# A change to a kernel

A Trainium2 kernel in raw Bass. Each change is traced through the code before it is run; then its result is given, and at the end why.

## The inputs

From the reference program:

~~~python
D_MODEL = 1024
BATCH = 1
SEQ = 512
DEPTH = 2
GRID_W = 64
CTX_LEN = 256
CONV_DIM = 512
CONV_K = 31
ML_HEADS = 4
ML_HEAD_DIM = 128
ML_DIM = ML_HEADS * ML_HEAD_DIM
ML_CHUNK = 128
MLA_HEADS = 8
QK_NOPE = 64
QK_ROPE = 32
V_HEAD = 64
Q_LORA = 768
KV_LORA = 256
ROPE_THETA = 10000.0
ROPE_FREQ = QK_ROPE // 4
MLA_SCALE = (QK_NOPE + QK_ROPE) ** -0.5
Q_BLOCK = 128
D_FF = 4 * D_MODEL
N_BRANCH = 3
LN_EPS = 1e-5
COLS = (2 * CONV_DIM, 3 * ML_DIM, ML_DIM, 4 * ML_HEADS, Q_LORA, KV_LORA, QK_ROPE, N_BRANCH * D_MODEL)
IN_SPLITS = tuple(int(s) for s in np.cumsum(COLS)[:-1])
N_IN = int(sum(COLS))
OFF_GIF = COLS[0] + COLS[1] + COLS[2]
DEPTH_2 = 1
PLE_DIM = 256
D_MIX = D_MODEL
W_GRP = D_MIX // 4
N_HEADS_GRP = 4
HEAD_DIM = W_GRP // N_HEADS_GRP
GMLP_CHUNK = 128
RGLRU_CONV = 4
RGLRU_C = 8.0
HGRN_CHUNK = 64
POOL_WINDOWS = (2, 4, 8, 16)
D_FF_2 = 2816
FFN_CONV = 3
EPS = 1e-6
COLS_A = 2 * W_GRP
COLS_B = 2 * W_GRP
COLS_C = 4 * W_GRP
COLS_D = W_GRP
OFF_B = COLS_A
def setup_inputs(seed=0):
    out = dict(first_inputs(seed))
    for name, value in second_inputs(seed + 1).items():
        if name != "x":
            out[name + "_2"] = value
    return out
def setup_inputs(seed=0):
    import zlib
    import numpy as np
    out = dict(_drawn_inputs(seed))
    spreads = {}
    factors = {'ctx': 6.951,
     'c_ctx': 6.052,
     'b_mod': 5.621,
     'b_dw': 8.0,
     'conv_norm_g': 8.0,
     'conv_norm_b': 8.0,
     'mlstm_norm_g': 8.0,
     'q_norm_g': 8.0,
     'w_uq': 8.0,
     'kv_norm_g': 8.0,
     'w_ukv': 3.712,
     'w_mla_out': 3.668,
     'b_out': 8.0,
     'b1': 8.0,
     'b2': 8.0,
     'norm1_g_2': 3.866,
     'a_ln_g_2': 128.163,
     'a_ln_b_2': 125.559,
     'b_ba_2': 154.335,
     'b_bx_2': 58.915,
     'c_norm_g_2': 86.627,
     'norm2_g_2': 13.272,
     'ffn_conv_b_2': 13.236,
     'norm3_g_2': 200.0,
     'final_g_2': 24.188,
     'a_bs_2': 17.13,
     'b_conv_b_2': 20.849,
     'd_scale_2': 13.355,
     'p_2': 8.0,
     'w_pe_2': 8.0,
     'w_pg_2': 8.0}
    for name, (base, spread) in spreads.items():
        noise = np.random.default_rng([zlib.crc32(name.encode()), seed]).standard_normal(out[name].shape)
        drawn = base * np.exp(spread * noise) if base else spread * noise
        out[name] = jnp.asarray(drawn.astype(out[name].dtype))
    for name, factor in factors.items():
        out[name] = (out[name] * factor).astype(out[name].dtype)
    return out
~~~

## The kernel

This version passes the check below. Parts that the changes do not touch are left out, as marked.

~~~python
from contextlib import ExitStack
import numpy as np
import concourse.bass as bass
from concourse import mybir
F32 = mybir.dt.float32
F32R = mybir.dt.float32r
I32 = mybir.dt.int32
ALU = mybir.AluOpType
ACT = mybir.ActivationFunctionType
AX = mybir.AxisListType
P = 128
D = 1024
KT = D // P
TX, TC = 512, 256
T = TX + TC
# ... lines 16 to 19 left out
CONV_DIM, CONV_K = 512, 31
PAD = CONV_K // 2
ML_HEADS, DH = 4, 128
MLA_HEADS, NOPE, ROPE, VH = 8, 64, 32, 64
# ... lines 24 to 33 left out
SLOTS = 4
GROUP = P
SLOT = KT * GROUP
MOD_FIRST = 16
MOD_HEAD = [[(0, n) for n in range(MOD_FIRST, 48)] + [(1, n) for n in range(MOD_FIRST)], [(1, n) for n in range(MOD_FIRST, 48)]]
LEAD = 2
# ... lines 40 to 43 left out
        self.sem, self.before = sem, 0
    def at(self, k):
        return self.before + k
# ... lines 47 to 49 left out
    def __init__(self, name, first, groups, loads, body, split, split_first, looped, kts=None):
        self.kts = kts or [KT] * body
        self.name, self.first, self.groups, self.loads, self.body = name, first, groups, loads, body
        self.looped = looped
        self.split, self.split_first = split, split_first
# ... lines 55 to 61 left out
def constants():
# ... lines 63 to 75 left out
    for d in range(ROPE):
        axis, half, k = d // (2 * f), d // f % 2, d % f
        ang = where[axis] * inv[k]
        src = d + f if half == 0 else d - f
# ... lines 80 to 139 left out
def plan_weights(core, a):
    runs, core.runs = [], {}
    def add(name, groups, loads, body=4, split=True, looped=True, kts=None):
        before = runs[-1] if runs else None
        run = Run(name, before.first + before.groups if runs else 0, groups, loads, body,
                  [split] * body if isinstance(split, bool) else split,
                  before.split_first + before.split_total if runs else 0,
                  looped and groups // body >= 3 and split in (True, False), kts)
        runs.append(run)
        core.runs[name] = run
# ... lines 150 to 160 left out
    for l in range(DEPTH):
# ... lines 162 to 175 left out
        def heads(slot, i, q, l=l, uq=tiled(a["w_uq"][l]), ukv=tiled(a["w_ukv"][l])):
# ... lines 177 to 180 left out
            if kind == "kv":
                dst = slot.rearrange("p (j h c) -> p j h c", j=2, c=NOPE)
                src = ukv[:, n, :].rearrange("p (h j c) -> p j h c", j=2, c=NOPE)
# ... lines 184 to 208 left out
    core.run_list = runs
    core.n_groups = runs[-1].first + runs[-1].groups
def load_weights(core, sp, upto):
    for run in core.run_list:
# ... lines 213 to 239 left out
    core.loaded = max(core.loaded, min(upto, core.n_groups))
# ... lines 241 to 247 left out
def split_count(run, i, q):
    return run.split_first + run.split_before(q) + 1 + i * sum(run.split)
def split_slot(run, q):
    return (run.split_first + run.split_before(q)) % LEAD
def high_part(core, act, run, i, q):
    slot = landed(core, act, run, i, q)
    order = [x for x in range(run.body) if run.split[x]]
    at = order.index(q) - LEAD
    if isinstance(i, int) and i == 0 and at < 0:
        split = [r.first + g for r in core.run_list for g in range(r.groups) if r.split[g % r.body]]
        at = split.index(run.first + q) - LEAD
        if at >= 0:
            act.wait_ge(core.weights_used.sem, split[at] + 1)
    else:
        act.wait_ge(core.weights_used.sem, group_done(core, run, i - (at < 0), order[at]))
    n = run.kts[q] * P
    act.activation(core.ring_high[:, split_slot(run, q), 0:n], core.ring[:, slot, 0:n], ACT.Copy).then_inc(core.high_ready.sem, 1)
def low_part(core, pool, run, i, q):
# ... lines 266 to 272 stand in the diff
        n = run.groups // run.body
        ahead_of = made if r == 0 else 0
        order = [x for x in range(run.body) if run.split[x]]
        unrolled = 1 if ahead_of else 0
        for q in order[ahead_of:] if unrolled else []:
            low_part(core, pool, run, 0, q)
# ... lines 279 to 287 left out
def first_low_parts(core, pool, run):
    order = [x for x in range(run.body) if run.split[x]]
    for q in order[:LEAD]:
        low_part(core, pool, run, 0, q)
def bodies(eng, n, before=0):
# ... lines 293 to 298 left out
def ahead(core, act, run, i, q, last):
    order = [x for x in range(run.body) if run.split[x]]
    at = order.index(q) + LEAD
# ... lines 302 to 305 left out
def first_high_parts(core, act, run):
    order = [x for x in range(run.body) if run.split[x]]
    for q in order[:LEAD]:
        high_part(core, act, run, 0, q)
def group_done(core, run, i, q):
    return run.first + q + 1 + run.body * i
def bank(core, b, width):
    return core.ps[:, b * 512:b * 512 + width]
def gemm(core, f, width=T):
    return bank(core, 2 * f, width)
def product(core, pe, run, i, q, use, f, high, low, kts=KT, width=T, first=True, last=True, m=P, ready=None, cuts=None, between=None, late=0, ks=None, done=True):
# ... lines 317 to 321 left out
    cuts = cuts or [(a, b, a) for a, b in parts(width)]
# ... lines 323 to 328 left out
        for a, b, at in cuts:
# ... lines 330 to 333 left out
        for a, b, at in cuts:
# ... lines 335 to 349 left out
def paired_products(core, pe, run, q, uses, f, high, low, width, ready, kts=KT):
# ... lines 351 to 384 left out
def view(core, at, n, width=T):
    return core.arena[:, at:at + n * width].rearrange("p (f t) -> p f t", t=width)
A_QT, A_KT, A_VA, A_SIGO = 0, 3072, 6144, 9240
# ... lines 388 to 390 left out
PADX, PADC = TX + 2 * PAD, TC + 2 * PAD
PADS = PADX + PADC
A_MLA = A_QT
SPARE = 4 * PADS
# ... lines 395 to 405 left out
def col(core, name, k=0, n=1):
    return core.vec[:, core.cols[name] + k:core.cols[name] + k + n]
SHARE = 3
def setup_stage(core, a):
    nc, run = core.nc, core.runs["mod0"]
# ... lines 411 to 461 left out
        for j, src in enumerate((a["c"].rearrange("o (r p) -> (o r) p", p=P), a["c_ctx"].rearrange("(r p) -> r p", p=P))):
# ... lines 463 to 532 left out
    for at in (8, 32):
# ... lines 534 to 540 left out
        self.core, self.high, self.low = core, high, low
        self.made, self.high_made, self.ready = core.flag("features_made"), core.flag("features_high_made"), core.flag("features_ready")
        self.pool_ready = core.flag("features_ready_from_pool")
# ... lines 544 to 548 left out
        ready = self.pool_ready if eng is self.core.nc.gpsimd else self.ready
# ... lines 550 to 559 left out
    def wait(self, eng, k):
        eng.wait_ge(self.ready.sem, self.ready.at(k + 1))
# ... lines 562 to 574 left out
class Modulated(Features):
# ... lines 576 to 579 left out
        self.spans = [(j, a, b) for j, (a, b) in enumerate(((0, TX), (TX, T))) if a < w]
        self.made_by_act = self.core.flag("features_made_by_act")
    def make_high(self, act, free=None):
# ... lines 583 to 595 left out
    def make_low(self, dve, free=None):
# ... lines 597 to 608 left out
    def low_part(self, dve, k):
        by_act = sum(x < k for x in ACT_TILES)
        if k in ACT_TILES:
            dve.wait_ge(self.made_by_act.sem, self.made_by_act.at(by_act + 1))
        else:
            dve.wait_ge(self.made.sem, self.made.at(k + 1 - by_act))
        dve.wait_ge(self.high_made.sem, self.high_made.at(k + 1))
        dve.tensor_tensor(self.low[:, k, 0:self.w], self.tmp[:, k % 2, 0:self.w], self.high[:, k, 0:self.w].bitcast(F32),
                          ALU.subtract).then_inc(self.ready.sem, 1)
# ... lines 618 to 641 left out
def project_stage(core, l, seam=None):
    nc, both = core.nc, l == 0
    wx = T if both else TX
    runs = {n: core.runs[f"{n}{l}"] for n in ("conv", "cq", "ckv", "small", "o", "qkv")}
    sig_ready, val_ready = core.flag("gate_sigmoid_ready"), core.flag("conv_input_ready")
# ... lines 647 to 650 left out
    logged, rstd_step, scaled = core.flag("low_rank_logged"), core.flag("low_rank_rstd_step"), core.flag("low_rank_scaled")
# ... lines 652 to 657 left out
    used, free = core.weights_used, core.tile_free
    pads = core.conv[:, PADS:5 * PADS].rearrange("p (f t) -> p f t", t=PADS)
    conv = conv_view(core)
    qt, kt, sigo = view(core, A_QT, 4), view(core, A_KT, 4), view(core, A_SIGO, 4)
    cq, ckv, gif = ranks_view(core, R_CQ, 6), ranks_view(core, R_CKV, 2), ranks_view(core, R_GIF, 1)
    sig, tmp = view(core, A_SIGO, 2), view(core, A_SIGO + 2 * T, 2)
# ... lines 664 to 671 left out
    spans = [(0, TX, 0), (TX, T, PADX)][:2 if both else 1]
    order = [(name, g) for name in runs for g in range(runs[name].groups)]
    width = {"conv": wx, "o": wx, "cq": wx, "ckv": T, "small": T}
    def tokens(name, g):
        return (wx if g < 4 else T) if name == "qkv" else width[name]
    def group(name, g):
        return runs[name], g // 4, g % 4
    block = core.block
    @block.sync
    def _(sp):
        if seam is not None:
            sp.wait_ge(used.sem, core.runs[f"conv{l}"].first)
        sp.dma_start(core.rope, core.rope_input).then_inc(core.rope_loaded.sem, 16)
        prefetch(core, sp, f"qkv{l}")
# ... lines 686 to 692 stand in the diff
            nc.gpsimd.memset(pads[:, :, a:b], 0.0).then_inc(pads_clear.sem, 1)
        low_parts(core, pool, runs["conv"], made=LEAD)
        nc.gpsimd.memset(rows[gates.both], 0.0).then_inc(cleared.sem, 1)
        nc.gpsimd.memset(core.gates[gates.both, 0:T + 32], 0.0).then_inc(cleared.sem, 1)
# ... lines 697 to 703 stand in the diff
                nc.gpsimd.tensor_tensor(logsig, below, logsig, ALU.subtract).then_inc(log_ready.sem, 1)
    @block.tensor
    def _(pe):
        high, low = core.u.operands()
        ready = lambda k: core.u.wait(pe, k)
        for n, (name, g) in enumerate(order):
            if seam is None or n > 1:
                product(core, pe, *group(name, g), n // 2, n % 2, high, low, width=tokens(name, g),
                        m=QH if name == "small" else P, ready=ready if n == 0 else None)
            elif n == 0:
# ... lines 714 to 745 left out
            elif (name, g) == ("qkv", 7):
# ... lines 747 to 752 left out
                        mm = pe.matmul(fades[d][:, h * 6:(h + 1) * 6], core.misc[gates.rd[d], h * P:(h + 1) * P],
                                       gates.mrow[gates.rd[d], 6:12], start=True, stop=True)
# ... lines 755 to 760 stand in the diff
        else:
            high_part(core, act, *group("conv", 0))
            for k in range(KT):
                seam.high(act, 0, k)
# ... lines 765 to 775 stand in the diff
                    seam.root(act, 1)
                for k in range(2 * g - 10, 2 * g - 6) if g > 3 else ():
# ... lines 778 to 796 stand in the diff
                    act.wait_ge(bias_ready.sem, bias_ready.at(1))
                    act.wait_ge(scaled.sem, scaled.at(8))
                act.activation(kt[:, g - 4, 0:w], src, ACT.Identity, bias=kb[:, g - 4:g - 3], scale=ks).then_inc(free[f].sem, 1)
            elif name == "qkv":
                act.activation(vt_view(core, g - 8), src, ACT.Identity, bias=col(core, f"b_qkv{l}", g)).then_inc(free[f].sem, 1)
            elif name == "o":
                if g == 0:
                    act.wait_ge(val_ready.sem, val_ready.at(4 * len(spans)))
                act.activation(sigo[:, g, 0:w], src, ACT.Sigmoid, bias=col(core, f"b_o{l}", g)).then_inc(free[f].sem, 1)
            elif name == "cq":
# ... lines 807 to 817 left out
            if (name, g) == ("o", 0):
                act.wait_ge(spread_summed.sem, spread_summed.at(1))
                for j, (_, _, w, _, rows_of) in enumerate(norms):
                    act.activation(partial[rows_of, j, 0:w], gemm(core, 2 + j, w)[rows_of], ACT.Copy).then_inc(spread_copied.sem, 1)
            elif (name, g) == ("o", 3):
                act.wait_ge(totals_ready.sem, totals_ready.at(1))
                for j, (_, tiles, w, _, _) in enumerate(norms):
                    act.activation(rstd[:, j, 0:w], gemm(core, 2 + j, w), ACT.Ln, scale=1.0 / (32 * tiles * P),
                                   bias=core.eps[:, 0:1]).then_inc(logged.sem, 1)
# ... lines 827 to 832 stand in the diff
                act.activation(logsig, logsig, ACT.Exp, scale=-1.0).then_inc(gate_step.sem, 1)
                act.wait_ge(gate_step.sem, gate_step.at(2))
                act.activation(logsig, logsig, ACT.Ln, bias=1.0).then_inc(gate_step.sem, 1)
            elif (name, g) == ("qkv", 6):
# ... lines 837 to 841 left out
            elif (name, g) == ("qkv", 8):
# ... lines 843 to 849 left out
    def _(dve):
        if seam is None:
            dve.wait_ge(core.flag("mod_added").sem, core.flag("mod_added").at(0))
# ... lines 853 to 858 stand in the diff
            dve.wait_ge(used.sem, group_done(core, *group("conv", 2 * q + 1)))
            dve.wait_ge(sig_ready.sem, sig_ready.at(q + 1))
            for a, b, at in spans:
                nc.vector.scalar_tensor_tensor(pads[:, q, at + PAD:at + PAD + b - a], gemm(core, 1)[:, a:b],
                                               col(core, f"b_conv{l}", q), sig[:, q % 2, a:b], ALU.add,
                                               ALU.mult).then_inc(val_ready.sem, 1)
            dve.wait_ge(val_ready.sem, val_ready.at((q + 1) * len(spans)))
            dve.sem_inc(free[1].sem, 1)
# ... lines 867 to 937 left out
        def taps(f, lo, hi):
            with dve.Fori(lo, hi) as t:
                for j, (a, b, at) in enumerate(spans):
                    dve.wait_ge(conv_step.sem, t * n + (conv_step.at(CONV_K * f * n) - n + j + 1))
                    nc.vector.scalar_tensor_tensor(conv[:, f, a:b], pads[:, f, bass.ds(t + at, b - a)],
                                                   w_dw[:, bass.ds(t, 1), f], conv[:, f, a:b], ALU.mult,
                                                   ALU.add).then_inc(conv_step.sem, 1)
        conv_input(0)
        for f in range(4):
            if f:
                dve.wait_ge(conv_step.sem, conv_step.at(CONV_K * f * n))
            for a, b, at in spans:
# ... lines 950 to 962 stand in the diff
                scale_low_rank()
                core.gate_rows = gate_rows()
    if seam is None:
# ... lines 966 to 968 left out
    sig_ready.passed(4)
    val_ready.passed(4 * len(spans))
    conv_step.passed(CONV_K * 4 * len(spans))
# ... lines 972 to 984 left out
    def add(self, x, n, before=0):
# ... lines 986 to 989 left out
class TokenScale:
    def __init__(self, core, rstd, half, squares, count=D, name="token"):
        self.core, self.rstd, self.half, self.squares, self.count = core, rstd, half, squares, count
        self.summed, self.logged, self.step = (core.flag(f"{name}_{n}") for n in ("summed", "logged", "step"))
    def sum(self, pe):
        total = self.core.flag("square_step")
        pe.wait_ge(total.sem, total.at(0))
        pe.matmul(self.squares, self.core.ones, self.core.square_sum, start=True, stop=True).then_inc(self.summed.sem, 1)
# ... lines 998 to 1016 left out
def attention_stage(core, l):
    nc, both = core.nc, l == 0
    run = core.runs[f"heads{l}"]
# ... lines 1020 to 1027 left out
    at = NT * MLA_HEADS * VH
# ... lines 1029 to 1033 left out
    spread = core.conv[:, SPARE:SPARE + 2 * P].rearrange("p (i t) -> p i t", t=P)
# ... lines 1035 to 1079 left out
    def _(pe):
# ... lines 1081 to 1154 left out
        for t in range(NT):
# ... lines 1156 to 1161 left out
            elif t >= 4:
                done = s["v_copied" if t % 2 == 0 else "v_copied_by_act"]
# ... lines 1164 to 1191 left out
                mm.then_inc(s["spread"].sem, 1)
# ... lines 1193 to 1227 left out
            act.wait_ge(c["centered"].sem, c["centered"].at(f + 1))
# ... lines 1229 to 1241 left out
                    act.wait_ge(c["scaled"].sem, c["scaled"].at(f + 1))
# ... lines 1243 to 1249 left out
                act.wait_ge(c["scaled"].sem, c["scaled"].at(4))
# ... lines 1251 to 1261 left out
                act.wait_ge(s["spread"].sem, s["spread"].at(n // 2 + 1))
# ... lines 1263 to 1272 left out
        pool.wait_ge(c["scaled"].sem, c["scaled"].at(4))
# ... lines 1274 to 1311 left out
                                           ALU.add).then_inc(c["centered"].sem, 1)
# ... lines 1313 to 1326 left out
            nc.vector.tensor_tensor(z[:, f, 0:wz], z[:, f, 0:wz], mean[:, 0:wz], ALU.mult).then_inc(c["scaled"].sem, 1)
# ... lines 1328 to 1376 left out
                    ("spread", tiles // 2), ("spread_copied", tiles // 2)):
# ... lines 1378 to 1388 left out
    at = R_CQ
# ... lines 1390 to 1610 left out
    core.head_norm = HeadNorm(core, l, s, hs, mean_var, shift, sigo, mla, mla_out, ntk, len(outs), n_steps, pool_steps[outs[-1]],
                              heads_of_act, lambda dve: moments(dve, stat_late))
class HeadNorm:
    def __init__(self, core, l, s, hs, mean_var, shift, sigo, mla, mla_out, ntk, n_outs, n_steps, n_added, of_act, late_moments):
        self.core, self.l, self.s, self.hs, self.mean_var, self.shift, self.sigo = core, l, s, hs, mean_var, shift, sigo
# ... lines 1616 to 1663 left out
                vector.tensor_scalar(z, z, v[:, c, h, 0:1], v[:, c, h, 1:2], ALU.subtract, ALU.mult).then_inc(s["scaled"].sem, 1)
    def turn(self, pe, use):
        s, free = self.s, self.core.tile_free
        for i, h in enumerate(self.turns):
            done, k = (s["scaled_by_act"], self.of_act.index(h)) if h in self.of_act else (s["scaled"], (0, 3).index(h))
# ... lines 1669 to 1692 left out
def merge_stage(core, l):
    nc, both = core.nc, l == 0
    w = T if both else TX
    runs = [core.runs[f"{n} branch{l}"] for n, _, _ in BRANCHES]
    branches = [{"mla": view(core, A_MLA, 4), "conv": conv_view(core), "mlstm": view(core, A_SIGO, 4)}[n] for n, _, _ in BRANCHES]
    merged = view(core, 0, KT)
    sig, prod = view(core, A_VA, 2), view(core, A_VA + 2 * T, 2)
# ... lines 1700 to 1703 left out
    used, free = core.weights_used, core.tile_free
# ... lines 1705 to 1717 left out
        high, low = core.u.operands()
        ready = lambda k: core.u.wait(pe, k)
        norm.banks_free(pe)
        for b, run in enumerate(runs):
# ... lines 1722 to 1736 left out
        for b, run in enumerate(runs):
# ... lines 1738 to 1776 left out
        for b, run in enumerate(runs):
# ... lines 1778 to 1816 left out
def scale_residual(core, act, l, g, bias, spans, after=None):
    ready = core.flag("gated_bias_ready")
# ... lines 1819 to 1830 left out
def add_total(core, dve, k, w, x_ready, before=0):
# ... lines 1832 to 1839 left out
class Seam:
    def __init__(self, core, l, following, ranges, tiles, cols, gains, spans, first_gain, first_bias):
        self.core, self.nc, self.l, self.following, self.ranges = core, core.nc, l, following, ranges
        self.y, self.square_total, self.total = tiles[0:2], tiles[2], tiles[3]
        self.width, self.split = ranges[-1][1], len(ranges) == 2
        self.tokens = [range(a // P, b // P) for a, b in ranges]
        self.cols, self.spans = cols, spans
# ... lines 1847 to 1856 stand in the diff
    def shift_sum(self, a, b):
        return gemm(self.core, 2, 1024)[:, a:b]
# ... lines 1859 to 1865 left out
        at = 5 * 512 + TC if j == 2 else 7 * 512 + 8 * j
        return self.core.ps[:, at + t:at + t + n]
    def col(self, j, h):
        t = self.tokens[h]
        return self.cols[:, 8 * j + t[0]:8 * j + t[0] + len(t)]
# ... lines 1871 to 1892 left out
    def sum_last(self, pe, h):
# ... lines 1894 to 1905 left out
        mm.then_inc(self.s["squares_summed"].sem, 1)
    def spread(self, pe, h):
        self.wait(pe, "chain", 1 + 8 * (h + 1))
        for i, t in enumerate(self.tokens[h]):
            mm = pe.matmul(self.wide_root(h)[:, i * P:(i + 1) * P], self.cols[:, 8 * 5 + t:8 * 5 + t + 1].to_broadcast([P, P]),
# ... lines 1911 to 1920 stand in the diff
        g, b = (col(self.core, f"ln2_{n}{l}", 0, KT).unsqueeze(2).to_broadcast([P, KT, s]) for n in "gb")
        v.tensor_tensor(self.gain, g, self.first_gain, ALU.mult).then_inc(self.s["gains"].sem, 1)
        v.tensor_tensor(self.bias, b, self.first_gain, ALU.mult).then_inc(self.s["gains"].sem, 1)
        self.wait(dve, "gains", 2)
        if self.first_bias is not None:
            v.tensor_tensor(self.bias, self.bias, self.first_bias, ALU.add).then_inc(self.s["gains"].sem, 1)
            self.wait(dve, "gains", 3)
# ... lines 1928 to 1942 left out
            v.tensor_scalar(self.cols[:, 0:n], self.col_sum(0, 0, n), 1.0 / P, None, ALU.mult).then_inc(self.s["chain"].sem, 1)
# ... lines 1944 to 1951 left out
    def center(self, dve, h, k):
        a, b = self.ranges[h]
        x = self.core.x[:, k, a:b]
# ... lines 1955 to 1961 stand in the diff
        self.wait(dve, "chain", 1)
        self.wait(dve, "cols_summed", h + 1)
        v.scalar_tensor_tensor(mean, self.of_tokens(1, h), 1.0 / D, shift, ALU.mult, ALU.subtract).then_inc(step, 1)
        self.wait(dve, "chain", at + 1)
        v.tensor_tensor(mean, mean, mean, ALU.mult).then_inc(step, 1)
        for k in between[0:1]:
            self.center(dve, h, k)
        self.wait(dve, "chain", at + 2)
        self.wait(dve, "squares_summed", h + 1)
        v.scalar_tensor_tensor(var, self.of_tokens(2, h), 1.0 / D, mean, ALU.mult, ALU.subtract).then_inc(step, 1)
        self.wait(dve, "chain", at + 3)
        v.tensor_scalar(half, var, -0.5, -0.5 * LN_EPS, ALU.mult, ALU.add).then_inc(step, 1)
        for k in between[1:]:
            self.center(dve, h, k)
        self.wait(dve, "root", h + 1)
        v.reciprocal(rstd, root).then_inc(step, 1)
        for n in range(2):
            self.wait(dve, "chain", at + 5 + n)
# ... lines 1980 to 1985 stand in the diff
        act.activation(out[:, a:b], self.y[k % 2][:, a:b], ACT.Square).then_inc(self.s["squared"].sem, 1)
    def root(self, act, h):
        self.wait(act, "chain", 1 + 8 * h + 3)
        act.activation(self.col(4, h), self.col(2, h), ACT.Sqrt, bias=self.core.eps[:, 0:1]).then_inc(self.s["root"].sem, 1)
    def evict_late(self, dve):
        run, (a, b) = self.core.runs[f"mlp{self.l}"], self.ranges[1]
        for k in (KT - 2, KT - 1):
            x = self.core.x[:, k, a:b]
            dve.wait_ge(self.core.weights_used.sem, group_done(self.core, run, run.groups // run.body - 1, KT + k))
            self.nc.vector.scalar_tensor_tensor(x, gemm(self.core, k % 2)[:, a:b], self.core.mod[self.l][:, 40 + k, 1:2], x, ALU.mult,
# ... lines 1996 to 2016 left out
        self.nc.vector.tensor_tensor(x, x, self.wide_root(h), ALU.mult).then_inc(self.s["scaled"].sem, 1)
    def make_by_dve(self, dve, k):
        a, b = self.ranges[0]
        gain, bias = self.scalars(k, 0)
# ... lines 2021 to 2023 left out
            .then_inc(self.s["made"].sem, 1)
    def high(self, act, h, k):
        a, b = self.ranges[h]
        gain, bias = self.scalars(k, h)
        self.wait(act, "scaled", KT * h + k + 1)
        act.activation(self.operand(self.u.high, k, h), self.core.x[:, k, a:b], ACT.Identity, scale=gain, bias=bias)\
            .then_inc(self.s["high"].sem, 1)
        if h or k not in self.by_dve:
            self.pend_free(act, h, k)
            act.activation(self.pending(k, h), self.core.x[:, k, a:b], ACT.Identity, scale=gain, bias=bias)\
                .then_inc(self.s["made_by_act"].sem, 1)
    def low(self, eng, h, k):
        if h == 0 and k in self.by_dve:
            self.wait(eng, "made", self.by_dve.index(k) + 1)
# ... lines 2038 to 2064 stand in the diff
                self.wait(act, "made", self.by_dve.index(k) + 1)
            x = self.core.x[:, k, a:b]
            ins = act.activation(x, x, ACT.Identity, scale=col(self.core, f"ln2_g{self.l}", k), bias=col(self.core, f"ln2_b{self.l}", k))
        ins.then_inc(self.s["x_made"].sem, 1)
    def finish_by_dve(self, dve, k):
# ... lines 2070 to 2072 left out
        if k not in self.by_dve:
            self.wait(dve, "made_by_act", k + 1 - sum(x < k for x in self.by_dve))
        else:
            self.wait(dve, "made", self.by_dve.index(k) + 1)
        self.nc.vector.tensor_scalar(x, x, col(self.core, f"ln2_g{self.l}", k), col(self.core, f"ln2_b{self.l}", k), ALU.mult,
                                     ALU.add).then_inc(self.s["x_made_by_dve"].sem, 1)
    def passed(self):
        n = len(self.ranges)
# ... lines 2081 to 2088 stand in the diff
        self.core, self.nc, self.seam, self.rstd = core, core.nc, seam, rstd
        self.mean, self.half, self.first, self.exact = (cols[:, 4 * n:4 * n + 4] for n in range(4))
        self.sums, self.wide = seam.col_sum(2, 0, NTX), bank(core, 7, TX)
        self.s = {n: core.flag("ts_" + n) for n in ("squared", "added", "summed", "root", "step", "spread", "rstd")}
    def wait(self, eng, name, n):
        eng.wait_ge(self.s[name].sem, self.s[name].at(n))
    def square(self, act, tiles):
        seam = self.seam
# ... lines 2097 to 2111 left out
    def sum(self, pe):
        self.wait(pe, "added", KT - 1)
        for t in range(NTX):
            mm = pe.matmul(self.sums[:, t:t + 1], self.seam.square_total[:, t * P:(t + 1) * P], self.core.ones[:, 0:1], start=True, stop=True,
                           skip_group_check=True)
        mm.then_inc(self.s["summed"].sem, 1)
    def root(self, act):
        self.wait(act, "step", 1)
        act.activation(self.first, self.mean, ACT.Sqrt, bias=self.core.eps[:, 1:2]).then_inc(self.s["root"].sem, 1)
# ... lines 2121 to 2134 left out
    def spread(self, pe):
# ... lines 2136 to 2139 left out
        mm.then_inc(self.s["spread"].sem, 1)
# ... lines 2141 to 2147 left out
def out_mlp_stage(core, l, seam):
    nc, both = core.nc, l == 0
    w = T if both else TX
    spans = spans_of(both)
    ns = len(spans)
    run_out, run = core.runs[f"out{l}"], core.runs[f"mlp{l}"]
    quarters = run.groups // run.body
    used, free, scaled = core.weights_used, core.tile_free, core.flag("residual_scaled")
    merged_split, split, u = core.flag("merged_split"), core.hidden, core.u
# ... lines 2157 to 2166 left out
    gain, bias, res_bias = (core.seam[:, 16 * n:16 * n + 8 * ns].rearrange("p (k j) -> p k j", j=ns) for n in range(3))
    res_gain, cols = core.seam[:, 48:56], core.seam[:, 56:60]
    if both:
        cuts = [(0, 512, 0), (512, T + 4, 512)]
        pieces = [(a, b, lambda t, a=a, b=b: t[:, a:b]) for a, b in spans]
        result = [lambda f, a=a, b=b: gemm(core, f)[:, a:b] for a, b in spans]
    else:
        cuts = [(0, 256, 0), (256, TX + 2, 512)]
# ... lines 2175 to 2181 left out
    def made(k):
# ... lines 2183 to 2191 left out
    def _(pe):
        high, low = split.operands()
# ... lines 2194 to 2212 left out
        high, low = u.operands()
        pe.wait_ge(s["gains_split"].sem, s["gains_split"].at(2))
        for i in range(quarters):
# ... lines 2216 to 2227 left out
            between = {1: shift, KT - 1: lambda: seam.sum_early(pe, 0)}
            for q in range(KT):
                split_here = seam.split and q >= KT - 2
                product(core, pe, run, i, KT + q, use(i, KT + q), q % 2, *hidden, width=w, late=0 if q else 2, ready=hidden_ready,
                        between=between.get(q), cuts=[(0, TX, 0)] if split_here else None,
                        done=seam.s["half_done"] if split_here else True)
# ... lines 2234 to 2312 left out
    def _(dve):
# ... lines 2314 to 2326 left out
        def center(t):
            dve.wait_ge(s["shift_ready"].sem, s["shift_ready"].at(1))
            if t >= 2:
                dve.wait_ge(s["square_step"].sem, s["square_step"].at(t - 1))
            nc.vector.tensor_tensor(y[t % 2][:, 0:w], core.x[:, t, 0:w], shift[:, 0:w], ALU.subtract).then_inc(s["y_made"].sem, 1)
# ... lines 2332 to 2339 left out
        def add_branch(q, gates, ready, n=ns):
# ... lines 2341 to 2368 left out
        ready = core.flag("gated_bias_ready")
# ... lines 2370 to 2390 left out
        for i, last in bodies(dve, quarters, 1):
# ... lines 2392 to 2416 left out
            for q in range(KT):
# ... lines 2418 to 2420 left out
                else:
                    dve.wait_ge(used.sem, group_done(core, run, i, KT + q))
                dve.wait_ge(scaled.sem, scaled.at(2 * KT))
                add_branch(q, 40, lambda: dve.wait_ge(free[q % 2].sem, free[q % 2].at(4 + 4 + q // 2 + 1) + 8 * i), 1 if split_here else ns)
# ... lines 2425 to 2431 stand in the diff
    for f in free[0:2]:
# ... lines 2433 to 2435 left out
    for n, k in (("gain_step", 7), ("gains_split", 2), ("u_high", KT), ("u_split", KT),
# ... lines 2437 to 2439 left out
                 ("hidden_ready", hidden), ("centered", KT), ("normalised", KT)):
# ... lines 2441 to 2467 left out
def mixer_stage(core, a, seam):
    nc, run = core.nc, core.runs["in2"]
    used, free, split, take = core.weights_used, core.tile_free, core.u, core.take
# ... lines 2471 to 2523 left out
    args, expd, made, pairs, picked = (f("hg_" + n) for n in ("factor_args", "factor_exp", "factors_made", "pairs_summed",
# ... lines 2525 to 2529 left out
    mean_summed, mean_ready, centered, v_squared, v_scaled, v_normed = (f("value_" + n) for n in (
        "mean_summed", "mean_ready", "centered", "squares_ready", "scaled", "normed"))
    pool_step, pool_summed, o_copied = f("pool_step"), f("pool_summed"), f("hg_out_copied")
    pooled_made, xc_gated, normed, spread = f("mix_pooled"), f("mix_gated"), f("mix_normed"), f("hg_spread")
# ... lines 2534 to 2540 left out
    def _(dve):
# ... lines 2542 to 2718 left out
        for f in range(2):
            dve.wait_ge(spread.sem, spread.at(f + 1))
            link(nc.vector.scalar_tensor_tensor(o[:, f], o[:, f], col(core, "c_norm_g"), pairs_bank(f), ALU.mult, ALU.mult))
            nc.vector.tensor_tensor(mix[:, 4 + f], o[:, f], g_[:, f], ALU.mult).then_inc(normed.sem, 1)
        for k in (4, 5):
# ... lines 2724 to 2730 stand in the diff
        nc.gpsimd.memset(core.xd[:, :, 0:POOL_PAD], 0.0)
        nc.gpsimd.memset(att, 0.0).then_inc(cleared.sem, 1)
# ... lines 2733 to 2737 left out
        def window(lev):
            src, dst = sums[(lev + 1) % 2] if lev else core.xd, sums[lev % 2]
# ... lines 2740 to 2767 left out
    def _(pe):
# ... lines 2769 to 2872 left out
        for i in range(run.groups):
            if i == 0:
                paired_products(core, pe, run, 0, 0, 0, high, low, TX, lambda k: seam.wait_features(pe, 0, k))
            elif i > 1:
                product(core, pe, run, i // 4, i % 4, i // 3, i % 3, high, low, width=TX,
                        between={2: lambda: x_sum.sum(pe), 17: last_sums}.get(i))
# ... lines 2879 to 3396 left out
def build(nc, a, out):
    core = Core()
    core.nc = nc
    with ExitStack() as ctx:
        def sb(name, shape):
            return ctx.enter_context(nc.sbuf_tensor(name, shape, F32))
# ... lines 3403 to 3416 left out
        core.ring_high, core.ring_low = (ctx.enter_context(nc.sbuf_tensor(f"weights_{part}", [P, LEAD, SLOT], F32R))
# ... lines 3418 to 3420 left out
        def space(stack, name, n, side="left"):
            return stack.enter_context(nc.sbuf_tensor(name, [P, n], F32, side=side))[:, :]
# ... lines 3423 to 3531 left out
~~~

## The check

Each version is built for the chip and then run in the instruction-level simulator with its race detector on. The run must end, and the outputs must be finite and agree with the reference within bounds. A version can fail by a data race, a semaphore race, a deadlock, NaN or inf, wrong values, a read of memory that it has not written, or a refusal by the build. The simulator fills memory that was never written with NaN and refuses most reads of bytes that still belong to an earlier tile.

## Change 1, to the kernel above

~~~diff
--- before.py
+++ after.py
@@ -266,7 +266,7 @@
     n = run.kts[q] * P
     high = core.ring_high[:, split_slot(run, q), 0:n]
     pool.wait_ge(core.high_ready.sem, split_count(run, i, q))
-    core.nc.gpsimd.tensor_tensor(core.ring_low[:, split_slot(run, q), 0:n], core.ring[:, (run.first + q) % SLOTS, 0:n],
+    pool.tensor_tensor(core.ring_low[:, split_slot(run, q), 0:n], core.ring[:, (run.first + q) % SLOTS, 0:n],
                                  high.bitcast(F32), ALU.subtract).then_inc(core.split_ready.sem, 1)
 def low_parts(core, pool, *runs, made=0):
     for r, run in enumerate(runs):
@@ -686,7 +686,7 @@
     @block.gpsimd
     def _(pool):
         if seam is not None:
-            seam.make_low_by_pool(pool)
+            seam.first_weight_lows(pool)
             pool.wait_ge(used.sem, core.runs[f"conv{l}"].first)
         edges = [(0, PAD), (PAD + TX, PADX + PAD), (PADX + PAD + TC, PADS)]
         for a, b in edges:
@@ -697,7 +697,7 @@
         low_parts(core, pool, *list(runs.values())[1:-1])
         for g in range(12):
             low_part(core, pool, *group("qkv", g))
-            if g == 1:
+            if g == 2:
                 pool.wait_ge(gate_step.sem, gate_step.at(3))
                 nc.gpsimd.tensor_scalar(below, gif_rows, 0.0, None, ALU.min).then_inc(gate_step.sem, 1)
                 pool.wait_ge(gate_step.sem, gate_step.at(4))
@@ -755,6 +755,13 @@
                 mm.then_inc(cols_turned.sem, 1)
     @block.scalar
     def _(act):
+        def open_gate(q):
+            act.wait_ge(used.sem, group_done(core, *group("conv", 2 * q)))
+            if q >= 2:
+                act.wait_ge(val_ready.sem, val_ready.at((q - 1) * len(spans)))
+            act.activation(sig[:, q % 2, 0:wx], gemm(core, 0, wx), ACT.Sigmoid, bias=col(core, f"b_conv{l}", 4 + q)).then_inc(sig_ready.sem, 1)
+            act.wait_ge(sig_ready.sem, sig_ready.at(q + 1))
+            act.sem_inc(free[0].sem, 1)
         if seam is None:
             act.wait_ge(core.flag("mod_added").sem, core.flag("mod_added").at(0))
             core.u.make_high(act)
@@ -765,11 +772,13 @@
                 if k == 1:
                     high_part(core, act, *group("conv", 1))
             act.activation(core.eps[:, 3:4], core.eps[:, 0:1], ACT.Sigmoid)
+            open_gate(0)
+            high_part(core, act, *group(*order[LEAD]))
             for k in (KT - 2, KT - 1):
                 seam.square(act, k, *seam.ranges[1], k + 3)
         act.activation(kb, col(core, f"b_qkv{l}", 4, 4), ACT.Copy, scale=ks).then_inc(bias_ready.sem, 1)
         for n, (name, g) in enumerate(order):
-            if n + LEAD < len(order):
+            if n + LEAD < len(order) and (n or seam is None):
                 high_part(core, act, *group(*order[n + LEAD]))
             if seam is not None and (name, g) in (("conv", 3), ("conv", 5), ("conv", 7)):
                 if g == 3:
@@ -778,19 +787,14 @@
                     seam.high(act, 1, k)
             if seam is not None and 8 <= n < 8 + KT:
                 seam.finish(act, n - 8)
-            if name == "conv" and g % 2:
+            if name == "conv":
+                if g % 2 == 0 and (g or seam is None):
+                    open_gate(g // 2)
                 continue
             f, w = n % 2, tokens(name, g)
             src = gemm(core, f, w)
             act.wait_ge(used.sem, group_done(core, *group(name, g)))
-            if name == "conv":
-                q = g // 2
-                if q >= 2:
-                    act.wait_ge(val_ready.sem, val_ready.at((q - 1) * len(spans)))
-                act.activation(sig[:, q % 2, 0:wx], src, ACT.Sigmoid, bias=col(core, f"b_conv{l}", 4 + q)).then_inc(sig_ready.sem, 1)
-                act.wait_ge(sig_ready.sem, sig_ready.at(q + 1))
-                act.sem_inc(free[f].sem, 1)
-            elif name == "qkv" and g < 4:
+            if name == "qkv" and g < 4:
                 act.activation(qt[:, g, 0:w], src, ACT.Identity, bias=col(core, f"b_qkv{l}", g)).then_inc(free[f].sem, 1)
             elif name == "qkv" and g < 8:
                 if g == 4:
@@ -827,6 +831,7 @@
                 for j, (_, _, w, _, _) in enumerate(norms):
                     act.wait_ge(logged.sem, logged.at(j + 1))
                     act.activation(rstd[:, j, 0:w], rstd[:, j, 0:w], ACT.Exp, scale=-0.5).then_inc(rstd_step.sem, 1)
+            elif (name, g) == ("qkv", 0):
                 act.wait_ge(cleared.sem, cleared.at(2))
                 act.activation(logsig, gif_rows, ACT.Abs).then_inc(gate_step.sem, 1)
                 act.wait_ge(gate_step.sem, gate_step.at(1))
@@ -853,6 +858,7 @@
             core.u.make_low(dve)
         else:
             seam.make(dve, 0, range(KT), last=True)
+            seam.second_weight_low(dve)
             seam.evict_late(dve)
         dve.wait_ge(pads_clear.sem, pads_clear.at(3))
         def conv_input(q):
@@ -950,13 +956,16 @@
                 nc.vector.tensor_scalar(conv[:, f, a:b], pads[:, f, at:at + b - a], w_dw[:, 0, f:f + 1],
                                         col(core, f"b_dw{l}", f), ALU.mult, ALU.add).then_inc(conv_step.sem, 1)
             if f == 0:
+                cuts = (1, 11, 21, CONV_K) if seam is None else (1, 9, 12, 15)
                 for q in range(1, 4):
-                    taps(0, 10 * q - 9, 10 * q + 1)
+                    taps(0, cuts[q - 1], cuts[q])
                     conv_input(q)
                     if seam is not None and q == 1:
                         seam.chain(dve, 1, (0, 1, 2))
                     elif seam is not None:
                         seam.make(dve, 1, range(4 * q - 8, 4 * q - 4), last=q == 3)
+                if cuts[3] < CONV_K:
+                    taps(0, cuts[3], CONV_K)
             else:
                 taps(f, 1, CONV_K)
             if f == 2:
@@ -1847,10 +1856,10 @@
         n = KT * spans
         self.gain, self.bias = (gains[:, j * n:(j + 1) * n].rearrange("p (k j) -> p k j", j=spans) for j in range(2))
         self.first_gain, self.first_bias = first_gain, first_bias
-        self.by_dve, self.by_pool = (0, 3, 6), (1, 3, 5)
+        self.by_dve = (0, 4)
         self.s = {n: core.flag("sm_" + n) for n in (
             "half_done", "shift_summed", "total", "y_made", "squared", "square_step", "evicted_late", "summed", "cols_summed",
-            "squares_summed", "chain", "root", "spread", "centered", "scaled", "high", "made", "made_by_act", "ready", "pool_ready",
+            "squares_summed", "chain", "root", "spread", "centered", "scaled", "high", "made", "made_by_act", "ready", "weight_low",
             "gains", "x_made", "x_made_by_dve")}
     def wait(self, eng, name, n):
         eng.wait_ge(self.s[name].sem, self.s[name].at(n))
@@ -1911,10 +1920,7 @@
                            self.core.ident, start=True, stop=True, skip_group_check=True)
         mm.then_inc(self.s["spread"].sem, 1)
     def wait_features(self, pe, h, k):
-        if h == 0 and k in self.by_pool:
-            self.wait(pe, "pool_ready", self.by_pool.index(k) + 1)
-        else:
-            self.wait(pe, "ready", KT * h + k + 1 - sum(x < k or h > 0 for x in self.by_pool))
+        self.wait(pe, "ready", KT * h + k + 1)
     def fold_gains(self, dve):
         v, l, s = self.nc.vector, self.l, self.spans
         dve.wait_ge(self.core.flag("mod_added").sem, self.core.flag("mod_added").at(0))
@@ -1955,7 +1961,7 @@
         if k == 0:
             self.wait(dve, "summed", h + 1)
         self.nc.vector.scalar_tensor_tensor(x, self.wide_sum(h), -1.0 / D, x, ALU.mult, ALU.add).then_inc(self.s["centered"].sem, 1)
-    def chain(self, dve, h, between=()):
+    def chain(self, dve, h, between=(), behind=()):
         v, step = self.nc.vector, self.s["chain"].sem
         at = 1 + 8 * h
         shift, mean, var, half, root, rstd = (self.col(j, h) for j in range(6))
@@ -1980,6 +1986,8 @@
             v.tensor_tensor(half, half, rstd, ALU.mult).then_inc(step, 1)
         self.wait(dve, "chain", at + 7)
         v.scalar_tensor_tensor(rstd, half, 1.5, rstd, ALU.add, ALU.mult).then_inc(step, 1)
+        for k in behind:
+            self.center(dve, h, k)
     def square(self, act, k, a, b, n):
         self.wait(act, "y_made", n)
         out = self.square_total if k == 0 else self.y[k % 2]
@@ -2038,27 +2046,32 @@
         else:
             self.wait(eng, "made_by_act", KT * h + k + 1 - sum(x < k or h > 0 for x in self.by_dve))
         self.wait(eng, "high", KT * h + k + 1)
-        done = self.s["pool_ready" if h == 0 and k in self.by_pool else "ready"]
         eng.tensor_tensor(self.operand(self.u.low, k, h), self.pending(k, h), self.operand(self.u.high, k, h).bitcast(F32),
-                          ALU.subtract).then_inc(done.sem, 1)
+                          ALU.subtract).then_inc(self.s["ready"].sem, 1)
     def make(self, dve, h, tiles, last=False):
         for k in tiles:
             self.scale(dve, h, k)
             if h == 0 and k in self.by_dve:
                 self.make_by_dve(dve, k)
-            if k + 3 < KT:
-                self.center(dve, h, k + 3)
-            if k and not (h == 0 and k - 1 in self.by_pool):
+            if k + 4 - h < KT:
+                self.center(dve, h, k + 4 - h)
+            if k:
                 self.low(dve, h, k - 1)
         if last:
             self.low(dve, h, KT - 1)
-    def make_low_by_pool(self, pool):
+    def second_weight_low(self, dve):
+        run = self.core.runs[self.following]
+        dve.wait_ge(self.core.split_ready.sem, split_count(run, 0, 0))
+        low_part(self.core, dve, run, 0, 1)
+        dve.wait_ge(self.core.split_ready.sem, split_count(run, 0, 1))
+        dve.sem_inc(self.s["weight_low"].sem, 1)
+    def first_weight_lows(self, pool):
         run = self.core.runs[self.following]
         low_part(self.core, pool, run, 0, 0)
-        self.low(pool, 0, self.by_pool[0])
-        low_part(self.core, pool, run, 0, 1)
-        for k in self.by_pool[1:]:
-            self.low(pool, 0, k)
+        if self.split:
+            self.wait(pool, "weight_low", 1)
+        else:
+            low_part(self.core, pool, run, 0, 1)
     def finish(self, act, k):
         for h, (a, b) in enumerate(self.ranges):
             if h == 0 and k in self.by_dve:
@@ -2081,8 +2094,8 @@
         for name, k in (("half_done", 2 * (n - 1)), ("shift_summed", 1), ("total", 5 + n), ("y_made", 6 + 2 * n), ("squared", 6 + 2 * n),
                         ("square_step", 5 + n), ("evicted_late", 2 * (n - 1)), ("summed", n), ("cols_summed", n), ("squares_summed", n),
                         ("chain", 1 + 8 * n), ("root", n), ("spread", n), ("centered", KT * n), ("scaled", KT * n), ("high", KT * n),
-                        ("made", len(self.by_dve)), ("made_by_act", KT * n - len(self.by_dve)), ("ready", KT * n - len(self.by_pool)),
-                        ("pool_ready", len(self.by_pool)), ("gains", 2 if self.first_bias is None else 3), ("x_made", KT if self.split else 4), ("x_made_by_dve", 0 if self.split else 4)):
+                        ("made", len(self.by_dve)), ("made_by_act", KT * n - len(self.by_dve)), ("ready", KT * n),
+                        ("weight_low", n - 1), ("gains", 2 if self.first_bias is None else 3), ("x_made", KT if self.split else 4), ("x_made_by_dve", 0 if self.split else 4)):
             self.s[name].passed(k)
 class TokenSquares:
     def __init__(self, core, seam, rstd, cols):
@@ -2425,7 +2438,7 @@
                 if last:
                     dve.wait_ge(free[q % 2].sem, added(q))
                     seam.add_tile(dve, q, *(seam.ranges[0] if split_here else (0, w)), False)
-        seam.chain(dve, 0, (0, 1, 2))
+        seam.chain(dve, 0, (0, 1), (2, 3))
     core.flag("total_step").passed(KT)
     core.flag("gated_bias_ready").passed(2)
     scaled.passed(2 * KT)
@@ -2724,7 +2737,7 @@
             split_mix(k)
     @block.gpsimd
     def _(pool):
-        seam.make_low_by_pool(pool)
+        seam.first_weight_lows(pool)
         pool.wait_ge(used.sem, run.first)
         nc.gpsimd.memset(core.diag, 0.0).then_inc(diag_clear.sem, 1)
         nc.gpsimd.memset(core.xb[:, :, 0:XB_PAD], 0.0)
~~~

### Trace

1. The diff in order.
 - `low_part`: `core.nc.gpsimd.tensor_tensor` becomes `pool.tensor_tensor`. Touches `ring_low` and `split_ready`.
 - Project pool block: `make_low_by_pool` becomes `first_weight_lows`; the gate-row wait moves from `g == 1` to `g == 2`.
 - Scalar block: new `open_gate(q)`. With a seam, `open_gate(0)` and `high_part` of `order[2]` move ahead of two squares. The gate log steps move from ("o", 3) to ("qkv", 0).
 - Vector block: adds `second_weight_low`; tap cuts become (1, 9, 12, 15) plus a tail up to 31.
 - Seam: `by_dve` becomes (0, 4), `by_pool` goes, flag `pool_ready` becomes `weight_low`; `wait_features`, `chain`, `low`, `make` and `passed` are recounted.
 - `out_mlp_stage`: `chain(dve, 0, (0, 1), (2, 3))`. The mixer's pool calls `first_weight_lows`.

2. Is `low_part` legal on the vector engine? `Seam.low` and `Modulated.low_part` already issue `eng.tensor_tensor(... .bitcast(F32), ALU.subtract)` through block engine objects. The operands are SBUF tiles of all 128 partitions starting in one quadrant, so the two-input hold and hang described in the Trainium skill's VectorE page do not arise. Legal.

3. Can two producers confuse `split_ready`? Let conv group 0 have count c. Pool's `low_part(..., 0, 0)` raises it to c. DVE runs `dve.wait_ge(core.split_ready.sem, split_count(run, 0, 0))`, then its subtract raises it to c+1. It waits for c+1 and issues `dve.sem_inc(self.s["weight_low"].sem, 1)`. Pool runs `self.wait(pool, "weight_low", 1)` before group 2 can give c+2. Only one increment is outstanding at any time. The sequencer increment follows a completion wait, so it cannot outrun the subtract, which is the hazard the Trainium skill's PSUM page warns of. Closed.

4. Do the two branches match `weight_low`? `evict_late` indexes `self.ranges[1]`, so the project seam has two ranges: `self.split` holds and `("weight_low", n - 1)` passes 1. For a one-range seam Pool makes both lows, nobody increments, and 0 is passed. Both agree.

5. Are the bytes of the DVE weight low ordered? `high_part` waits for `weights_used` two split groups back and for the landed weights, then increments `high_ready`. The DVE waits for that count inside `low_part`. PE consumption after c+1 covers the DVE read of the ring slot before the slot is reloaded. Ordered.

6. Features, h=0. `chain` centres tile 0, then 1, then `behind` centres 2 and 3. `make` centres `k + 4` for k=0..3, giving 4..7: eight in all. For h=1 `chain(dve, 1, (0, 1, 2))` centres three and `k + 3` gives 3..7: eight. Lows: k=1..7 makes lows 0..6, `last` makes 7. In h=1 the calls are range(0,4), giving lows 0..2, and range(4,8), giving 3..6 and then 7. `ready` reaches 8n and `wait_features` waits for `KT * h + k + 1`. The counts agree.

7. `by_dve` (0, 4): `made` ends at 2 and `made_by_act` at 8n-2. For low(0,5) the wait is 6-2=4: ACT has made 1, 2, 3, 5. For low(1,0) it is 9-2=7, while h=0 supplies only 6, so the seventh is h=1's tile 0. Right. The bodies of `pending` and `pend_free` are left out; the DVE issues low(k-1) in trip k before trip k+1, so low(2) is issued in trip 3, before tile 4 is made.

8. Can `center` of tiles 2 and 3 collide with PE's `spread`? PE waits for chain 1+8(h+1), the last chain increment, and then writes `wide_root`, while the DVE reads `wide_sum` for tiles 2 and 3. Their bank definitions are left out. For h=0 each is 512 fp32 wide, the size of one whole 2 KiB bank. Both stay live together, since `center` of a later tile follows `scale(0)`, so their bytes are disjoint. If each is bank aligned, the banks differ, and no collision arises under the PSUM page's bank × quadrant rule. The printed lines show no shared bank.

9. Deadlock at `open_gate(0)`? ACT waits for conv group 0 before squaring tiles 6 and 7 of the second range. In layer 1 `wx` is TX, so conv 0 needs only the h=0 features. Those come from `seam.make(dve, 0, range(KT), last=True)`, which needs ACT's highs 0..7, issued in the loop before `open_gate`. The second weight low needs `high_part` of conv 1, issued at k == 1. Nothing printed makes conv 0 need the two squares. The surrounding PE lines are left out. Then `high_part` of conv 2 waits for group 0's use, already met. DVE's `evict_late` precedes `conv_input(0)`, and its squares are unblocked once conv 0 is done. No cycle.

10. Does `sig[:, 0]` land on a tile the squares still use? Tile addresses are left out. Before the change the gate's own wait was only for conv 0's use. Moving the gate over the squares adds no overlap of bytes; that the tiles are disjoint is likely. The bank side: ACT reads bank 0; `evict_late` reads columns 512..767, banks 1 and 3. Disjoint.

11. Gate loop: with a seam, n=0 skips both `high_part` and the gate, each done once beforehand. For g=2, 4, 6 `open_gate(1..3)` runs; odd g continues. Without a seam g=0 opens gate 0 after `high_part` of `order[2]`. `val_ready` waits begin at q=2, as `sig` has two slots. `free[0]` gets four increments. Complete.

12. Taps: 1..8, 9..11, 12..14, 15..30, each t once; without a seam 1..10, 11..20, 21..30 and no tail. The wait `t * n + (...)` depends on absolute t, so splits do not matter. `conv_input(2)` needs `sig_ready` 3: gate 2 at n=4 follows ACT's root at n=3, which needs chain 1 step 3, issued after `conv_input(1)`. Highs 0..3 at n=5 need the scales after `conv_input(2)`, whose gate is already issued. `conv_input(3)` needs gate 3 at n=6, reached after those highs. Progresses.

13. Gate log: ACT issues `high_part` of qkv 2 at the start of qkv 0's turn, then evicts qkv 0 and makes steps 1..3. Pool makes lows 0, 1, 2 and then waits for step 3. PE needs only low 0 for ACT to get there. No cycle. With the old `g == 1` ACT would also have reached it; the shift only keeps low 2 ahead.

14. Pool's lost waits. In the project stage `weight_low` comes after h=0's low 7, stronger than the removed tiles 1, 3, 5. In the mixer Pool no longer waits for highs 1, 3, 5 before `memset(core.diag...)`, `xb`, `xd` and `att`; it has `high_ready` for two groups and `used >= run.first`. Whether these share bytes with a seam tile is left out. The old waits stopped at tile 5 and did not order tiles 6 and 7 either, which makes a reliance on them unlikely but not excluded.

15. `finish`: ACT waits for `made` on tiles 0 and 4 before rewriting x. `finish_by_dve` on tile 4 waits for `made`, and the DVE's own low(4) already waited for high 5 in count, which covers ACT's read. Closed.

16. No certain fault was found. The riskiest new step is the DVE's increment of `split_ready` for the second group, closed by the `split_ready` wait before it and by `self.wait(pool, "weight_low", 1)` after it. What remains is the mixer's earlier memsets and the centre reads beside `spread`, where addresses are not printed. The forecast is a pass, with a data race the leading alternative.

Verdict before the run: it passes the check (chance of passing: 77 in 100).

### Result

The version passed the check. It also gave the right result on a Trainium2 chip.

## Why change 1 passed

A near version failed with a semaphore race:

~~~text
SemaphoreRace: DVE (I-15719) increments semaphore 106:weights_split_2 from 154 to 155 and is not ordered after PE (I-14136)'s wait for it >= 154, which can be met by Pool (I-14054) (incremented it to 154) and also by this update: on hardware the wait may pass after either.
~~~

From that version to this one:

~~~diff
--- before.py
+++ after.py
@@ -2061,5 +2061,8 @@
             self.low(dve, h, KT - 1)
     def second_weight_low(self, dve):
-        low_part(self.core, dve, self.core.runs[self.following], 0, 1)
+        run = self.core.runs[self.following]
+        dve.wait_ge(self.core.split_ready.sem, split_count(run, 0, 0))
+        low_part(self.core, dve, run, 0, 1)
+        dve.wait_ge(self.core.split_ready.sem, split_count(run, 0, 1))
         dve.sem_inc(self.s["weight_low"].sem, 1)
     def first_weight_lows(self, pool):
~~~

The change gives one counter, `split_ready`, two producers: Pool makes the first weight low and the DVE the second. That is where it could most easily have broken.

The line that keeps it right is `dve.wait_ge(self.core.split_ready.sem, split_count(run, 0, 0))` in `second_weight_low`. It holds the DVE's increment until Pool's has arrived. After the subtract the DVE waits for `split_count(run, 0, 1)` and only then raises `weight_low`, on which Pool waits before it makes further lows.

The near version calls `low_part` directly. Its only wait there is on `high_ready`, ACT's work, which does not order the DVE behind Pool's low. The message shows the result on `weights_split_2`: Pool (I-14054) raises it to 154, PE (I-14136) waits for 154, and DVE (I-15719) raises it to 155 without being ordered after that wait. The DVE could increment first, and PE could then read the first group's `ring_low` before Pool had written it.

The deciding rule comes from the message: a wait must not be meetable by different, unordered increments. The run rejected the near version with both waits absent; which of the two alone would suffice is not run.

The trace in hindsight. The forecast was right. Step 3 decided it, naming both producers, the first `split_ready` wait and the `weight_low` handover; the near version's message confirms the hazard it closed. Step 10's banks hold: the operand of `evict_late` is `gemm(core, k % 2)[:, a:b]`, `gemm` starts at bank 2f, and the split product's `cuts=[(0, TX, 0)]` indicates that the second range starts at 512, so for k = 6 and 7 its columns lie in banks 1 and 3. ACT's gate there is `gemm(core, 0, wx)`, and the seamed call has wx = 512, which is bank 0. Steps 7, 8, 9, 10 and 14 rested partly on left-out lines; the pass settles those doubts for the simulator, and the correct chip run agrees.

To carry over. When a change moves one increment of a shared counting semaphore to another engine, check that the new producer's increment is ordered after the increments of the previous count or after the waits for that count, and that the old producer's next increment is ordered after the new one or after the waits for the new count.
